# A change to a kernel

A Trainium2 kernel in Tile. Each change is traced through the code before it is run; then its result is given, and at the end why.

## The inputs

From the reference program:

~~~python
D_MODEL = 1024
BATCH = 1
SEQ = 1024
DEPTH = 1
DEC_BATCH = 8
DEC_SEQ = 1
PAST_LEN = 8192
PAGE_SIZE = 128
N_META = 16
D_MIX = D_MODEL
HG_WIDTH = D_MIX // 2
HG_HEAD_DIM = 128
HG_HEADS = HG_WIDTH // HG_HEAD_DIM
HG_CHUNK = 64
SSM_WIDTH = D_MIX - HG_WIDTH
SSM_HEAD_DIM = 64
SSM_HEADS = SSM_WIDTH // SSM_HEAD_DIM
SSM_GROUPS = 2
SSM_STATE = 128
SSM_CHUNK = 128
CONV_WIDTH = 4
CONV_DIM = SSM_WIDTH + 2 * SSM_GROUPS * SSM_STATE
D_FF = 2816
D_IN_PROJ = 4 * HG_WIDTH + SSM_WIDTH + CONV_DIM + SSM_HEADS
SPLITS = (HG_WIDTH, 2 * HG_WIDTH, 3 * HG_WIDTH, 4 * HG_WIDTH,
          4 * HG_WIDTH + SSM_WIDTH, 4 * HG_WIDTH + SSM_WIDTH + CONV_DIM)
EPS = 1e-6
kernel_name = 'hymba_hgrn2_mamba2_macaron_step'
_drawn_inputs = setup_inputs
def setup_inputs(seed: int = 0) -> dict:
    key = jax.random.key(seed)
    ks = jax.random.split(key, 32)
    f32 = jnp.float32
    def nrm(k, shape, scale):
        return scale * jax.random.normal(k, shape, f32)
    L = DEPTH
    dt0 = jnp.exp(jax.random.uniform(ks[20], (L, SSM_HEADS), f32, math.log(1e-3), math.log(1e-1)))
    return {
        'x_prompt': nrm(ks[0], (BATCH, SEQ, D_MODEL), 1.0),
        'x_sample': nrm(ks[1], (DEC_BATCH, DEC_SEQ, D_MODEL), 1.0),
        'state_hgrn': nrm(ks[2], (L, DEC_BATCH, HG_HEADS, HG_HEAD_DIM, HG_HEAD_DIM), 0.3),
        'state_ssm': nrm(ks[3], (L, DEC_BATCH, SSM_HEADS, SSM_HEAD_DIM, SSM_STATE), 0.1),
        'state_conv': nrm(ks[4], (L, DEC_BATCH, CONV_WIDTH - 1, CONV_DIM), 1.0),
        'meta_tokens': nrm(ks[5], (N_META, D_MODEL), 1.0),
        'lb_logits': nrm(ks[6], (L + 1, HG_WIDTH), 0.5),
        'norm_ffn1': 1.0 + nrm(ks[7], (L, D_MODEL), 0.02),
        'w_ffn1_gate': nrm(ks[8], (L, D_MODEL, D_FF), D_MODEL ** -0.5),
        'w_ffn1_up': nrm(ks[9], (L, D_MODEL, D_FF), D_MODEL ** -0.5),
        'w_ffn1_down': nrm(ks[10], (L, D_FF, D_MODEL), D_FF ** -0.5),
        'norm_mix': 1.0 + nrm(ks[11], (L, D_MODEL), 0.02),
        'w_in': nrm(ks[12], (L, D_MODEL, D_IN_PROJ), D_MODEL ** -0.5),
        'hg_norm': 1.0 + nrm(ks[13], (L, HG_WIDTH), 0.02),
        'conv_w': nrm(ks[14], (L, CONV_WIDTH, CONV_DIM), CONV_WIDTH ** -0.5),
        'conv_b': nrm(ks[15], (L, CONV_DIM), 0.01),
        'dt_bias': dt0 + jnp.log(-jnp.expm1(-dt0)),
        'a_log': jnp.log(jax.random.uniform(ks[21], (L, SSM_HEADS), f32, 1.0, 16.0)),
        'd_skip': 1.0 + nrm(ks[16], (L, SSM_HEADS), 0.1),
        'ssm_norm': 1.0 + nrm(ks[17], (L, SSM_WIDTH), 0.02),
        'w_out': nrm(ks[18], (L, D_MIX, D_MODEL), D_MIX ** -0.5),
        'norm_ffn2': 1.0 + nrm(ks[19], (L, D_MODEL), 0.02),
        'w_ffn2_gate': nrm(ks[22], (L, D_MODEL, D_FF), D_MODEL ** -0.5),
        'w_ffn2_up': nrm(ks[23], (L, D_MODEL, D_FF), D_MODEL ** -0.5),
        'w_ffn2_down': nrm(ks[24], (L, D_FF, D_MODEL), D_FF ** -0.5),
        'norm_final': 1.0 + nrm(ks[25], (D_MODEL,), 0.02),
    }
def setup_inputs(seed=0):
    import zlib
    import numpy as np
    out = dict(_drawn_inputs(seed))
    spreads = {}
    factors = {'norm_ffn1': 4.262,
     'hg_norm': 8.0,
     'conv_b': 4.043,
     'ssm_norm': 5.452,
     'norm_ffn2': 8.0,
     'norm_final': 2.804}
    for name, (base, spread) in spreads.items():
        noise = np.random.default_rng([zlib.crc32(name.encode()), seed]).standard_normal(out[name].shape)
        drawn = base * np.exp(spread * noise) if base else spread * noise
        out[name] = __import__('jax').numpy.asarray(drawn.astype(out[name].dtype))
    for name, factor in factors.items():
        out[name] = (out[name] * factor).astype(out[name].dtype)
    return out
~~~

## The kernel

This version passes the check below. Parts that the changes do not touch are left out, as marked.

~~~python
import math
from contextlib import ExitStack
import concourse.bass as bass
import concourse.tile as tile
from concourse import mybir
from concourse.masks import make_identity
from concourse._compat import with_exitstack
F32 = mybir.dt.float32
F32R = mybir.dt.float32r
U8 = mybir.dt.uint8
AF = mybir.ActivationFunctionType
ALU = mybir.AluOpType
# ... lines 13 to 22 left out
DFF = 2816
# ... lines 24 to 36 left out
class Pack:
    def __init__(self, K, tag="s"):
        self.K = K
        self.tag = tag
        self.left = 0
    def tile(self, shape, dt=F32):
# ... lines 43 to 45 left out
        if n > self.left:
            self.cur = self.K.slot(self.tag)
            self.left = SW
        t = self.cur[: shape[0], SW - self.left : SW - self.left + n]
        self.left -= n
# ... lines 51 to 55 left out
class Core:
# ... lines 57 to 62 left out
        self.tmp = ent(tc.tile_pool(name="tmp", bufs=2))
        self.sml = ent(tc.tile_pool(name="sml", bufs=2))
# ... lines 65 to 76 left out
        self.acc = self.banks_.enter_context(self.tc.tile_pool(name="acc", bufs=4 // n, space=PSUM))
# ... lines 78 to 89 left out
    def slot(self, tag, w=SW, dt=F32):
# ... lines 91 to 100 left out
        return self.acc.tile([P, 2, 512], F32, tag="acc", name=self.uid("acc"))
    def psum(self):
        assert not self.pairs
        return self.acc.tile([P, 512], F32, tag="acc", name=self.uid("acc"))
# ... lines 105 to 126 left out
    def mm3(self, ps, whi, wlo, xhi, xlo, first, last, more=False):
# ... lines 128 to 130 left out
        mm(ps, wlo, xhi, start=False, stop=last, skip_group_check=more)
    def rstd(self, out, ps, w, after=None):
# ... lines 133 to 161 left out
class Norm:
# ... lines 163 to 181 left out
    def begin(self, q, table=True):
        K = self.K
        if not self.spread and q // 2 not in self.rt:
            self.rt[q // 2] = K.t(2 * self.K.Q)
        ps = K.psm()
        K.nc.tensor.matmul(ps[:, :self.K.Q], K.ones[D], self.sq[q], start=True, stop=True)
        self.newton[q] = K.rstd(self.r(q), ps[:, :self.K.Q], self.K.Q, self.an if table else None)
    def end(self, q):
        self.begin(q)
# ... lines 191 to 235 left out
ORDER = (1, 6, 2, 5, 7, 3, 4)
class Blocks:
# ... lines 238 to 250 left out
    def sum_(self, p):
# ... lines 252 to 265 left out
    for c0, w in chunks:
        ps = K.psum()[:, :w]
        for k in range(KT):
            K.mm3(ps, wh[k], wl[k], K.xhi[k][:, c0 : c0 + w], K.xlo[k][:, c0 : c0 + w], k == 0, k == KT - 1)
        evac(c0, w, ps)
def proj_first(K, units):
    for c in CHUNKS:
        for wh, wl, evac in units:
            proj(K, wh, wl, evac, (c,))
class Fill:
    def __init__(self, K, units):
        self.K = K
        self.units = units
        self.done = set()
        self.jobs, self.period, self.n = [], 1, 0
        self.steps = self.run()
    def run(self):
        K = self.K
        def load(i):
            return [K.weights(w) for w in self.units[i][1]] if i < len(self.units) else None
        ahead = load(0)
        for i, (name, _, begin, seq) in enumerate(self.units):
            weights = ahead
            evs = begin()
            ahead = load(i + 1)
            for u, (c0, w) in seq:
                wh, wl = weights[u]
                ps = K.psum()[:, :w]
                for k in range(KT):
                    K.mm3(ps, wh[k], wl[k], K.xhi[k][:, c0 : c0 + w], K.xlo[k][:, c0 : c0 + w], k == 0, k == KT - 1)
                    if k == KT - 1:
                        evs[u](c0, w, ps)
                    yield
            self.done.add(name)
    def __call__(self, n):
        for _ in range(n):
            next(self.steps, None)
            self.n += 1
            if self.jobs and self.n % self.period == 0:
                self.jobs.pop(0)()
    def until(self, name):
        while name not in self.done:
            self(1)
class Steps:
    def __init__(self):
        self.steps = []
        self.at = {}
    def before(self, i, fn):
        self.at.setdefault(max(i, 0), []).append(fn)
    def add(self, mm, post=None):
        self.steps.append((mm, post))
    def run(self):
        for i, (mm, post) in enumerate(self.steps):
            for fn in self.at.pop(i, ()):
                fn()
            mm()
            if post:
                post()
        for i in sorted(self.at):
            for fn in self.at[i]:
                fn()
class Left:
    def __init__(self, K, srcs, n):
        self.K, self.n = K, n
        self.srcs = dict(zip((1, 7, 4, 2), srcs))
        self.raw, self.w = {}, {}
    def load(self, p):
        self.raw[p] = self.K.raw(self.n * P)
        self.K.nc.sync.dma_start(self.raw[p].rearrange("p (k c) -> p k c", k=self.n), self.srcs[p])
    def sum_(self, p):
        x, y, op = {5: (7, 4, ALU.add), 6: (5, 1, ALU.subtract), 7: (1, 7, ALU.subtract), 3: (2, 6, ALU.subtract)}[p]
        if p not in self.raw:
            self.raw[p] = self.K.raw(self.n * P)
        self.K.nc.vector.tensor_tensor(self.raw[p], self.raw[x], self.raw[y], op)
    def hi(self, p):
        self.w[p] = self.K.ws()
        self.K.nc.scalar.copy(self.w[p][:, : self.n * P], self.raw[p])
    def lo(self, p):
        w, t = self.n * P, self.w[p]
        self.K.nc.vector.tensor_sub(t[:, 512 : 512 + w], self.raw[p], t[:, :w].bitcast(F32))
# ... lines 346 to 357 stand in the diff
            for p, d in zip(ps, ds):
                S.before(s0 + d, lambda p=p, fn=fn: fn(p))
def product(K, ps, w, op, n, first, last, more=False):
    for k in range(n):
        ks = slice(k * K.Q, k * K.Q + K.Q)
        wh, wl = (w[:, o + k * P : o + k * P + P] for o in (0, 512))
        K.mm3(ps, wh, wl, op[0][:, ks], op[1][:, ks], first and k == 0, last and k == n - 1, more)
class Unit:
    def __init__(self, K, w, ops, n, post):
        self.K, self.w, self.ops, self.n, self.post = K, w, ops, n, post
        self.ps = {}
    def bank(self, p, cs, mis):
        b = {2: 1, 3: 5, 4: 7}.get(p, p)
        if (b, cs) not in self.ps:
            K = self.K
            if len(cs) == 2:
                self.ps[b, cs] = K.psum2()[:, :, :self.K.Q]
            else:
                self.ps[b, cs] = (K.psm() if mis and b == 7 else K.psum())[:, None, :self.K.Q]
        return self.ps[b, cs]
    def step(self, S, p, c, cs, mis=False):
        def mm():
            new = p in (1, 6, 5, 7)
            b = self.bank(p, cs, mis)
            product(self.K, b[:, cs.index(c)], self.w[p], self.ops[c][p], self.n, new, True, not new)
        S.add(mm, (lambda: self.post(p, slice(cs[0], cs[-1] + 1), self.bank(p, cs, mis))) if c == cs[-1] else None)
    def both(self, S):
        for p in ORDER:
            for c in range(2):
                self.step(S, p, c, (0, 1))
def halves(t):
    return t.rearrange("p (c t) -> p c t", c=2)
ORDER6 = (1, 6, 2, 5, 7, 4)
class Inner:
    def __init__(self, K, ops, op=None):
        self.K, self.ops = K, ops
        self.op = {} if op is None else op
        self.raw, self.w, self.ps = {}, {}, {}
        self.then, self.out = {}, {}
    def next(self):
        return Inner(self.K, self.ops, self.op)
    def half(self, c, h):
        n = 2 * self.K.Q
        return tuple(x[:, h * n : h * n + n] for x in self.ops[c].op[3])
    def operands(self):
        K, nc = self.K, self.K.nc
        n = 2 * K.Q
        t = K.slot("u", K.T)
        a, b, d = t[:, :n], t[:, n : 2 * n], K.slot("s", K.T)[:, :n]
        self.op.update({1: self.half(0, 0), 2: self.half(0, 1), 3: self.half(1, 1), 4: self.half(1, 0)})
        def whole(t, c, h):
            hi, lo = self.half(c, h)
            nc.vector.tensor_add(t, hi.bitcast(F32), lo.bitcast(F32))
        def cast(p, src):
            if p not in self.op:
                o = K.slot("s", K.T, F32R)
                self.op[p] = o[:, :n], o[:, n : 2 * n]
            nc.scalar.copy(self.op[p][0], src)
        def low(p, src):
            nc.vector.tensor_sub(self.op[p][1], src, self.op[p][0].bitcast(F32))
        sub = nc.vector.tensor_sub
        return [
            lambda: whole(a, 1, 0), lambda: whole(b, 0, 0), lambda: sub(b, a, b), lambda: cast(5, b), lambda: low(5, b),
            lambda: whole(d, 1, 1), lambda: sub(b, d, b), lambda: cast(6, b), lambda: low(6, b),
            lambda: sub(a, d, a), lambda: cast(7, a), lambda: low(7, a),
            lambda: whole(d, 0, 1), lambda: sub(b, d, b),
        ], [lambda: cast(4, b), lambda: low(4, b)]
    def begin(self, S, s0):
        K, nc = self.K, self.K.nc
        f, g = self.raw.pop(0), self.raw.pop(1)
        tmp = K.slot("u", K.T)
        s = tmp[:, :512]
        self.z, self.v = (tmp[:, 512 + i * K.Q : 512 + i * K.Q + K.Q] for i in range(2))
        def sums():
            nc.vector.tensor_add(s[:, :256], g[:, :256], g[:, 256:])
            nc.vector.tensor_sub(s[:, 256:], s[:, :256], f[:, :256])
        def sum7():
            nc.vector.tensor_sub(g[:, :256], f[:, :256], g[:, :256])
        def sum3():
            nc.vector.tensor_sub(f[:, 256:], f[:, 256:], s[:, 256:])
        def hi(i, src):
            self.w[i] = K.ws()
            nc.scalar.copy(self.w[i][:, : src.shape[1]], src)
        def lo(i, src):
            w = src.shape[1]
            nc.vector.tensor_sub(self.w[i][:, 512 : 512 + w], src, self.w[i][:, :w].bitcast(F32))
        for at, fn, *args in (
            (2, sums), (3, sum7), (5, hi, 0, f), (6, lo, 0, f), (6, sum3), (6, hi, 1, s), (7, lo, 1, s),
            (7, hi, 2, g), (8, lo, 2, g), (9, hi, 3, f[:, 256:]), (10, lo, 3, f[:, 256:]),
        ):
            S.before(s0 + at, lambda fn=fn, args=args: fn(*args))
# ... lines 449 to 461 left out
        w, (hi, lo) = self.w[i], self.op[p]
        for k in range(2):
            wh, wl = (w[:, x + k * P : x + k * P + P] for x in (o, 512 + o))
            ks = slice(k * K.Q, k * K.Q + K.Q)
            K.mm3(self.ps[b], wh, wl, hi[:, ks], lo[:, ks], new and k == 0, k == 1, not new)
    def post(self, p):
        nc = self.K.nc
        add = nc.vector.tensor_add
        z, v, x, y = self.z, self.v, self.out[0](), self.out[1]()
        ps = self.ps[{2: 1, 3: 5, 4: 7}.get(p, p)]
        if p == 1:
            nc.scalar.copy(z, ps)
        elif p == 6:
            add(v, ps, z)
            add(y, y, v[:, None, :].broadcast_to([P, 2, self.K.Q]))
            add(x[:, 1], x[:, 1], v)
        elif p == 5:
            add(y[:, 1], ps, y[:, 1])
        else:
            t = {7: y[:, 1], 2: x[:, 0], 3: x[:, 1], 4: y[:, 0]}[p]
            add(t, ps, t)
def pair(K, S, wg, wu, f, ops, spread, hid, late_r, first=None, inner=None):
    nc = K.nc
    fs = slice(f * P, f * P + P)
    s0 = len(S.steps)
    wait = late_r > 14
    tm = {}
    left = Left(K, [wg[:, 0:4, fs], wu[:, 0:4, fs], wu[:, 4:8, fs], wg[:, 4:8, fs]], 4)
    def temp(n, cs):
        if n not in tm:
            tm[n] = halves(K.t(2 * K.Q))
        return tm[n][:, cs]
    def times_r(n, i, cs, src=None):
        t = temp(n, cs)
        nc.vector.tensor_mul(t, t if src is None else src, spread.lanes(i, cs))
        return t
    def post(p, cs, b):
        if p == 1:
            nc.scalar.copy(temp("z", cs), b)
        elif p == 6:
            nc.vector.tensor_add(temp("v", cs), b, temp("z", cs))
        elif p == 2 and (f == 0 or wait and f == 1):
            nc.scalar.copy(temp("g0", cs), b)
        elif p == 2:
            t = times_r("g0", 0, cs, b)
            nc.scalar.activation(t, t, AF.Silu)
        elif p == 5:
            nc.vector.tensor_add(temp("x", cs), b, temp("v", cs))
        elif p == 7:
            nc.vector.tensor_add(temp("u1", cs), b, temp("x", cs))
            if inner:
                times_r("u1", 1, cs)
        elif p == 3:
            nc.vector.tensor_add(temp("g1", cs), b, temp("v", cs))
            if f == 0:
                return
            if wait and f == 1:
                silu(0, cs)
            silu(1, cs)
            times_r("u1", 1, cs)
        elif inner:
            t = temp("v", cs)
            nc.vector.tensor_add(t, b, t)
            tm["u0"] = tm["v"]
            times_r("u0", 0, cs)
            product_(0, cs)
        else:
            nc.vector.tensor_add(temp("u0", cs), b, temp("v", cs))
            if f == 0:
                return
            times_r("u0", 0, cs)
            for n in range(2):
                product_(n, cs)
    def silu(n, cs):
        t = times_r(f"g{n}", n, cs)
        nc.scalar.activation(t, t, AF.Silu)
    def product_(n, cs):
        if "h" not in tm:
            tm["h"] = True
            hid.append(K.slot("s", K.T))
# ... lines 542 to 548 stand in the diff
                for c in range(2):
                    unit.step(S, p, c, (0, 1))
        def keep():
            inner.raw[i] = left.raw[3]
        cs = slice(0, 2)
# ... lines 554 to 574 stand in the diff
        left.plan(S, s0, int(f == 1), 3 * int(f == 1))
        Unit(K, left.w, [o.op for o in ops], 4, post).both(S)
        return
    late = {}
    def post_first(p, cs, b):
        if p == 5:
            late[p] = b
        else:
            post(p, cs, b)
            if p == 6:
                post(5, cs, late[5])
    order = first(S, left)
    unit = Unit(K, left.w, [o.op for o in ops], 4, post_first)
    for ps_ in (order[:6], order[6:]):
        for c in range(2):
            for p in ps_:
                unit.step(S, p, c, (c,), True)
    cs = slice(0, 2)
    for i, (fn, *args) in enumerate(((silu, 0, cs), (silu, 1, cs), (times_r, "u0", 0, cs), (product_, 0, cs), (times_r, "u1", 1, cs), (product_, 1, cs))):
        S.before(s0 + late_r + i, lambda fn=fn, args=args: fn(*args))
FP = DFF // P // 2
DORDER = (1, 5, 6, 7, 3, 4, 2)
GROUPS = [(0, 4), (4, 4), (8, 3)]
class Hidden:
    def __init__(self, K):
        self.K = K
        self.d = {p: K.dram.tile([P, 2, FP, self.K.Q], F32, name=K.uid("hd")) for p in ORDER}
    def jobs(self, S, i, hid, e0, e1, inner):
        K = self.K
        t, b = {}, {}
        def block(n):
            return hid[n // 2][0][:, n % 2 * 2 * self.K.Q : n % 2 * 2 * self.K.Q + 2 * self.K.Q]
        def val(p):
            return b[p] if p in b else block({1: 0, 12: 1, 2: 2, 3: 3}[p])
        def sub(p, x, y):
            s = {5: 0, 6: 0, 7: 1, 4: 1}[p]
            if s not in t:
                t[s] = K.slot("s", self.K.T)
            o = (p in (6, 4)) * 2 * self.K.Q
            b[p] = t[s][:, o : o + 2 * self.K.Q]
# ... lines 615 to 625 stand in the diff
        op = [{}, {}]
        def load(g, c):
            i, n = GROUPS[g]
            op[c][g] = K.slot("u", n * self.K.Q, F32R), K.slot("u", n * self.K.Q, F32R)
            K.nc.sync.dma_start(op[c][g][1].bitcast(F32), self.d[p][:, c, i : i + n].rearrange("p n t -> p (n t)"))
        def hi(g, c):
            hi, lo = op[c][g]
            K.nc.scalar.copy(hi, lo.bitcast(F32))
        def lo(g, c):
            hi, lo = op[c][g]
            K.nc.vector.tensor_sub(lo, lo.bitcast(F32), hi.bitcast(F32))
        for (g, c), l, s in zip([(g, c) for g in range(3) for c in range(2)], *at):
            S.before(l, lambda g=g, c=c: load(g, c))
            S.before(s, lambda g=g, c=c: hi(g, c))
            S.before(s + 1, lambda g=g, c=c: lo(g, c))
        return op
def down(K, S, wdv, hidden, src, h, after):
    nc = K.nc
    s0 = len(S.steps)
    hs = []
    sums, w = {}, {}
    def tiles(j):
        for _ in range(2):
            h.append(K.slot("s", K.T))
            hs.append(h[-1].rearrange("p (c n t) -> p c n t", c=2, n=2))
    def residual(o, at):
        box = []
        def load():
            box.append(K.slot("u", K.T))
            nc.sync.dma_start(box[0], src(o))
        S.before(at - 8, load)
        S.before(at, lambda: nc.vector.tensor_add(h[o], h[o], box[0]))
    for o in range(KT):
        residual(o, s0 + 74 + 5 * o)
    def pieces(p, j, g, b, tag, late=0):
        i0, n = GROUPS[g]
        raw = {}
        def load(a):
            i, o = {11: (0, 0), 12: (1, 0), 21: (0, 1), 22: (1, 1)}[a]
            raw[a] = K.raw(n * P)
            nc.sync.dma_start(raw[a].rearrange("p (k c) -> p k c", k=n), wdv[:, 2 * i0 + i : 2 * (i0 + n) : 2, (2 * j + o) * P : (2 * j + o) * P + P])
        def val(x):
            return raw[x] if x in raw else sums[j, g]
        def sum_(x, y, op):
            if p == 5:
                if (j % 2, g) == (0, 0):
                    sums["slots"] = [K.slot("u", 1024) for _ in range(3)]
                sums[j, g] = sums["slots"][g][:, j % 2 * 512 : j % 2 * 512 + n * P]
            nc.vector.tensor_tensor(raw[22] if p == 7 else sums[j, g], val(x), val(y), op)
        def hi():
            src = val({1: 11, 7: 22, 4: 22, 2: 12}.get(p, 0))
            w[p, j, g] = K.ws() if tag is None else K.slot(tag, 1024, F32R)
            nc.scalar.copy(w[p, j, g][:, : n * P], src)
            box.append(src)
        def lo():
            t = w[p, j, g]
            nc.vector.tensor_sub(t[:, 512 : 512 + n * P], box[0], t[:, : n * P].bitcast(F32))
        box = []
        for a in {1: (11,), 5: (21, 22), 6: (11,), 7: (22,), 3: (12,), 4: (22,), 2: (12,)}[p]:
            S.before(b - 13, lambda a=a: load(a))
        if p in (5, 6, 7, 3):
            x, y = {5: (21, 22), 6: (0, 11), 7: (22, 0), 3: (12, 0)}[p]
            S.before(b - 9, lambda: sum_(x, y, ALU.add if p == 5 else ALU.subtract))
        S.before(b - 8 + late, hi)
        S.before(b - 7 + late, lo)
    def matmuls(p, j, g, c, op, ps):
        product(K, ps, w[p, j, g], op[c][g], GROUPS[g][1], g == 0, g == 2)
    def post(p, j, cs, b):
        if p == 1:
            tiles(j)
            for i in range(2):
                for n in range(2):
                    nc.scalar.mul(hs[2 * j + i][:, cs, n], b, 0.5)
            return
        for i, n in {5: ((0, 1), (1, 1)), 6: ((0, 1), (1, 0), (1, 1)), 7: ((1, 0), (1, 1)), 3: ((0, 1),), 4: ((1, 0),), 2: ((0, 0),)}[p]:
            t = hs[2 * j + i][:, cs, n]
            nc.vector.scalar_tensor_tensor(t, b, 0.5, t, ALU.mult, ALU.add)
        for i, n in {3: ((0, 1), (1, 1)), 4: ((1, 0),), 2: ((0, 0),)}.get(p, ()):
            if then:
                for c in range(cs.start, cs.stop):
                    then(2 * j + i, 2 * c + n)
    for a, p in enumerate(DORDER):
        b = s0 + 24 * a
        if a == 0:
            at = [b + k for k in (-14, -11, -11, -9, -9, -7)], [b + k for k in (-8, -7, -6, -5, -4, -2)]
        else:
            at = [b - 22 + 3 * m for m in range(6)], [b - 16 + 3 * m for m in range(6)]
        op = hidden.load(S, p, at)
        if a < 6:
            for j in range(KT // 2):
                box = []
                for g in range(3):
                    pieces(p, j, g, b + 6 * j + 2 * g, None)
                    for c in range(2):
                        def mm(p=p, j=j, g=g, c=c, op=op, box=box):
                            if not box:
                                box.append(K.psum2()[:, :, :K.Q])
                            matmuls(p, j, g, c, op, box[0][:, c])
                        S.add(mm, (lambda p=p, j=j, box=box: post(p, j, slice(0, 2), box[0])) if (g, c) == (2, 1) else None)
        else:
            S.before(b, lambda: K.banks(1))
            then = after(S, h, b - 48 + 24, b + 12, b + 24)
            for j in range(KT // 2):
                for g in range(3):
                    pieces(p, j, g, b + 3 * j + g, None if j < 2 else "u", (0, 0, 1, 2, 3, 4)[3 * j + g] if j < 2 else 0)
            for c in range(2):
                for j in range(KT // 2):
                    box = []
                    for g in range(3):
                        def mm(p=p, j=j, g=g, c=c, op=op, box=box):
                            if not box:
                                box.append(K.psum()[:, :K.Q])
                            matmuls(p, j, g, c, op, box[0])
                        S.add(mm, (lambda p=p, j=j, c=c, box=box: post(p, j, slice(c, c + 1), box[0][:, None])) if g == 2 else None)
def ffn(K, wg, wu, wd, ops, spread, src, first, after, late_r):
    NF = DFF // P
    wgv = wg.rearrange("(k p) c -> p k c", p=P)
    wuv = wu.rearrange("(k p) c -> p k c", p=P)
    wdv = wd.rearrange("(f p) c -> p f c", p=P)
    E = mybir.EngineType
    with K.tc.manual_schedule(engines={E.PE, E.DVE, E.Activation, E.SP}):
        S = Steps()
        S.before(14, lambda: K.banks(2))
        hidden = Hidden(K)
# ... lines 750 to 764 stand in the diff
                e.append(len(S.steps))
            hidden.jobs(S, i, hid, *([late_r + 6, max(late_r + 7, e[1])] if i == 0 else e), rec)
        h = []
        down(K, S, wdv, hidden, src, h, after)
        S.run()
    return h
def constants(K, a):
    nc = K.nc
    cst = K.const
    K.ident = cst.tile([P, P], F32, name="ident")
    make_identity(nc, K.ident)
    K.ones = {}
    for n in (1, D):
        K.ones[n] = cst.tile([P, P], F32, name=f"ones{n}")
        nc.vector.memset(K.ones[n], 1.0 / n)
    K.eps = cst.tile([P, 1], F32, name="eps")
    nc.vector.memset(K.eps, EPS)
    K.lna = cst.tile([P, 1], F32, name="lna")
    nc.vector.memset(K.lna, -math.log(2.0) / 3.0)
def parameters(K, a):
    nc = K.nc
    rows = {"norm_mix": 8, "norm_ffn2": 8, "conv_w": 32, "conv_b": 8, "hg_norm": 4, "ssm_norm": 4, "lb_logits": 8}
    off = {}
    n = 8
    prm = K.t(2 * P)
    nc.scalar.dma_start(prm[:8, P : 2 * P], a["norm_ffn1"].rearrange("l (k p) -> (l k) p", p=P))
    for name, r in rows.items():
        off[name] = (n, r)
        nc.gpsimd.dma_start(prm[n - 8 : n - 8 + r, :P], a[name].rearrange("l (k p) -> (l k) p" if len(a[name].shape) == 2 else "l j (k p) -> (l j k) p", p=P))
        n += r
    first = K.const.tile([P, 8], F32, name="col1")
    K.col = K.const.tile([P, n - 8], F32, name="col")
    K.pc = {name: K.col[:, o - 8 : o - 8 + r] for name, (o, r) in off.items()}
    K.pc["norm_ffn1"] = first
    def columns(dst, src):
        m = src.shape[0]
        ps = K.psm()
        nc.tensor.transpose(ps[:, :m], src, K.ident[:m, :m])
        nc.vector.tensor_copy(dst, ps[:, :m])
    return lambda: columns(first, prm[:8, P : 2 * P]), lambda: columns(K.col, prm[: n - 8, :P])
def constants_mix(K, a):
    nc = K.nc
    cst = K.const
    K.st, K.st0 = K.pack(), K.pack("u")
    K.tri = cst.tile([P, P], F32, name="tri")
    nc.gpsimd.affine_select(K.tri, K.ones[1], pattern=[[1, P]], compare_op=ALU.is_ge, fill=0.0, base=0, channel_multiplier=-1)
    K.mid = cst.tile([P, 32], U8, name="mid")
    for r in range(0, P, 32):
        nc.gpsimd.tensor_copy(K.mid[r : r + 32], K.ident[r : r + 32, r : r + 32])
    K.mask = {}
    for m in LEVELS[:5]:
        nb = 64 // m
        f = K.sml.tile([P, 64], F32, tag="mf", name=K.uid("mf"))
        fv = f.rearrange("p (b i) -> p b i", i=m)
        on = K.ones[1][:, :64].rearrange("p (b i) -> p b i", i=m)
        nc.gpsimd.affine_select(fv, on, pattern=[[-2 * m, nb], [0, m]], compare_op=ALU.is_ge, fill=0.0, base=0, channel_multiplier=1)
        nc.gpsimd.affine_select(fv, fv, pattern=[[2 * m, nb], [0, m]], compare_op=ALU.is_ge, fill=0.0, base=m - 1, channel_multiplier=-1)
        u = cst.tile([P, 16], U8, name=f"mask{m}")
        for r in range(0, P, 32):
            nc.gpsimd.tensor_copy(u[r : r + 32], f[r : r + 32, r // 2 : r // 2 + 16])
        K.mask[m] = u
    l0, l1 = K.pc["lb_logits"][:, 0:4], K.pc["lb_logits"][:, 4:8]
    e = K.st0.tile([P, 12])
    nc.vector.tensor_max(e[:, 8:12], l0, l1)
    nc.vector.tensor_sub(e[:, 0:4], l0, e[:, 8:12])
    nc.vector.tensor_sub(e[:, 4:8], l1, e[:, 8:12])
    nc.scalar.activation(e[:, 0:8], e[:, 0:8], AF.Exp)
    nc.vector.tensor_add(e[:, 8:12], e[:, 0:4], e[:, 4:8])
    nc.vector.reciprocal(e[:, 8:12], e[:, 8:12])
    K.lb = cst.tile([P, 4], F32, name="lb")
    K.oml = cst.tile([P, 4], F32, name="oml")
    nc.vector.tensor_mul(K.lb, e[:, 0:4], e[:, 8:12])
    nc.vector.tensor_scalar(K.oml, K.lb, -1.0, 1.0, ALU.mult, ALU.add)
    K.dtb = K.st.tile([P, 8])
    nc.sync.dma_start(K.dtb, a["dt_bias"].to_broadcast([P, 8]))
    K.an = K.st.tile([P, 8])
    nc.sync.dma_start(K.an, a["a_log"].to_broadcast([P, 8]))
    nc.scalar.activation(K.an, K.an, AF.Exp)
    nc.vector.tensor_scalar_mul(K.an, K.an, -1.0)
    K.dcol = K.st.tile([P, 4])
# ... lines 845 to 855 left out
class Input:
# ... lines 857 to 861 left out
        self.tiles = [(2 * Q * c + t0, min(P, 2 * Q - t0)) for c in range(2) for t0 in range(0, 2 * Q, P)]
# ... lines 863 to 865 left out
    def load(self, *tiles):
# ... lines 867 to 924 left out
    def rms(self):
# ... lines 926 to 928 left out
        for i, (t0, n) in enumerate(self.tiles):
# ... lines 930 to 948 left out
def ssm_project(K, a, o):
# ... lines 950 to 973 left out
    def unit(k):
        rt = K.slot("u", w=T + 3)
        nc.gpsimd.memset(rt[:, 0:3], 0.0)
        left = [3]
        def ev(c0, w, ps):
            nc.scalar.copy(rt[:, 3 + c0 : 3 + c0 + w], ps)
            left[0] -= 1
            if left[0] == 0:
# ... lines 982 to 1007 left out
def ssm_decay(K, dtT):
    nc = K.nc
    ps = K.psm()
    for c, (t0, n) in enumerate(CT):
# ... lines 1012 to 1049 left out
    last = small("last")
    nc.vector.tensor_copy(last[:, 0:72], pc_[:, 128:200])
    K.wdec = small("wdec")
    nc.vector.tensor_sub(K.wdec[:, 0:72], last[:, 0:72], K.cum[:, 0:72])
# ... lines 1054 to 1057 left out
    nc.scalar.activation(K.ecl[:, 0:72], last[:, 0:72], AF.Exp)
# ... lines 1059 to 1115 left out
        py = K.psm()
# ... lines 1117 to 1211 left out
def ssm_gate(K, a, g):
    nc = K.nc
    wv = a["w_in"][0].rearrange("(k p) c -> p k c", p=P)
    def begin():
        def evac(y):
            def ev(c0, w, ps):
                t = K.t(w)
                nc.scalar.activation(t, ps, AF.Silu)
                nc.vector.tensor_mul(y[:, c0 : c0 + w], y[:, c0 : c0 + w], t)
            return ev
        return [evac(K.y[2 * g + i]) for i in range(2)]
    return f"z{g}", [wv[:, :, C_Z + i * P : C_Z + (i + 1) * P] for i in (2 * g, 2 * g + 1)], begin, [(i, c) for c in CHUNKS_O for i in range(2)]
def ssm_norm(K, g, tag, fill):
# ... lines 1225 to 1237 left out
    for i, y in enumerate((ya, yb)):
        nc.vector.scalar_tensor_tensor(y, y, K.pc["ssm_norm"][:, 2 * g + i : 2 * g + i + 1], r, ALU.mult, ALU.mult)
def hgrn_unit(K, a, hd, x, u, later=None):
# ... lines 1241 to 1258 left out
    def begin():
        u[x] = K.slot("u", w=T - first)
        if x == "q":
            nc.gpsimd.memset(u[x][:, :NM], 0.0)
        if x == "f":
            u["k"] = K.slot("u", w=T)
        if later is not None:
            cs = slice(NM if x == "q" else 0, T - first)
            later.append(lambda: act(cs, u[x][:, cs]))
        return [ev]
    return f"{x}{hd}", [wv[:, :, col : col + P]], begin, [(0, c) for c in (CHUNKS_O if x in "qg" else CHUNKS)]
def hgrn_scan(K, a, o, hd, u, fill):
# ... lines 1271 to 1273 left out
        return K.sml.tile([r, w], F32, tag=tag, name=K.uid(tag), bufs=1)
# ... lines 1275 to 1291 left out
    for i, src in enumerate((q, f, kg)):
# ... lines 1293 to 1309 left out
    p8 = small("p8", 16, 16)
# ... lines 1311 to 1328 left out
    for li, m in enumerate(LEVELS):
# ... lines 1330 to 1366 left out
        fn = fp.tile([P, n])
        nc.vector.tensor_mul(fn, fv[:, :, 0], fv[:, :, 1])
        if m == 8:
            f16 = fn
        fe = fn
# ... lines 1372 to 1441 left out
def out_proj(K, a, h, part, ops, half, after=None):
# ... lines 1443 to 1459 left out
class Final:
# ... lines 1461 to 1463 left out
    def begin(self):
        K, n = self.K, self.n
        self.st = K.sml.tile([P, 4], F32, tag="ssq", name=K.uid("ssq"))
        self.yt = K.slot("u", D)
        self.ps = []
        for b in range(2):
            ps = K.psm()
            for k in range(4):
                K.nc.tensor.transpose(ps[:n, k * P : (k + 1) * P], self.h[4 * b + k][:, self.t0 : self.t0 + n], K.ident)
            K.nc.scalar.activation(self.yt[:n, 512 * b : 512 * b + 512], ps[:n], AF.Square, accum_out=self.st[:n, b : b + 1])
            self.ps.append(ps)
# ... lines 1475 to 1485 left out
class LastFinal:
    def __init__(self, K, o, h, nf, tiles):
        self.K, self.o, self.h, self.nf, self.tiles = K, o, h, nf, tiles
# ... lines 1489 to 1492 left out
    def first(self):
# ... lines 1494 to 1496 left out
        for j, i in enumerate(self.tiles):
# ... lines 1498 to 1502 left out
    def second(self):
        K, st = self.K, self.st
        self.ps = [K.psum(), K.psum(), K.psm()]
        for j, i in enumerate(self.tiles):
# ... lines 1507 to 1512 left out
    def third(self):
        K, st = self.K, self.st
        for j, i in enumerate(self.tiles):
# ... lines 1516 to 1519 left out
        for j, i in enumerate(self.tiles):
# ... lines 1521 to 1525 left out
def body(ctx, tc, a, o):
# ... lines 1527 to 1535 left out
    def before(S, i, *fns):
        for fn in fns:
            S.before(i, (lambda fn=fn: fn[0](*fn[1:])))
    def first1(S, w):
        o, e = ops
        x.load(0, 1, 2)
        K.keep_clock(14)
        w.load(1)
        x.load(3, 4)
        for p in (2, 7, 4):
            w.load(p)
        x.load(*range(5, 10))
        nc.scalar.preload_act_table_set("sqrt_and_others")
        columns1()
        for i in range(2):
            scaled, raw = x.place(i)
            K.keep_clock(4)
            for fn in (scaled, raw):
                fn(0)
                fn(1)
# ... lines 1556 to 1582 left out
        o.sum_(5)
        def tail():
            scaled, raw = x.place(9)
            for fn in (scaled, raw):
                fn(0)
                fn(1)
        before(S, 1, (o.cast, 5), (w.sum_, 5), (w.hi, 5), (o.sum_, 6), (x.store, 0), (columns,), (x.place_k, 0))
        before(S, 2, (o.low, 5), (o.cast, 6), (w.lo, 5), (w.sum_, 6), (w.hi, 6), (x.place_k, 1))
        before(S, 3, (o.low, 6), (o.sum_, 7), (w.lo, 6), (o.cast, 7), (w.sum_, 7), (w.sum_, 3), (w.hi, 7), (x.place_k, 2))
        before(S, 4, (o.low, 7), (w.lo, 7), (o.cast, 3), (w.hi, 3), (x.place_k, 3), (tail,))
        before(S, 5, (o.low, 3), (w.lo, 3), (e.cast, 1), (e.sum_, 5), (x.store, 1, (0,)), (x.place_k, 4), (x.place_k, 5))
        before(S, 6, (e.low, 1), (e.cast, 5), (o.sum_, 4), (x.place_k, 6), (x.place_k, 7))
        before(S, 7, (e.cast, 2), (e.low, 5), (e.low, 2), (e.sum_, 6), (x.store, 1, (1,)), (o.cast, 4), (e.cast, 6))
        before(S, 8, (o.low, 4), (e.sum_, 7), (e.low, 6), (e.cast, 7))
        before(S, 9, (e.sum_, 4), (e.low, 7), (e.cast, 3), (x.square, 9))
        before(S, 10, (e.low, 3), (e.cast, 4), (w.hi, 4), (w.lo, 4), (x.square, 0), (x.square, 1))
        before(S, 11, (e.low, 4), (x.square, 2))
        for i, n in enumerate((3, 5, 6, 7, 8)):
# ... lines 1601 to 1606 left out
    def after1(S, h, e3, e0, e1):
# ... lines 1608 to 1619 left out
        for q in (1, 3):
            S.before(e3 + q + 7, lambda q=q: nm.begin(q))
            S.before(e3 + q + 9, lambda q=q: nm.finish(q))
        S.before(e0, lambda: new_x(K))
        S.before(e0 + 2, lambda: nm.end(0))
        S.before(e0 + 2, lambda: x_mix(0))
        S.before(e0 + 2, lambda: x_mix(1))
        S.before(e0 + 3, lambda: spill(0))
        for i in range(3, 12):
            S.before(e0 + i, lambda: some(2))
        for q in (2, 3):
            if q == 2:
                S.before(e1, lambda: nm.end(2))
            S.before(e1, lambda q=q: x_mix(q))
        S.before(e1, lambda: some(99))
        S.before(e1, lambda: spill(1))
# ... lines 1636 to 1650 left out
    order = "q0 f0 v0 g0 q1 f1 v1 g1 z0 q2 f2 v2 g2 q3 f3 v3 z1 g3".split()
    raw = ("q0", "f0", "g0", "q1")
    K.y = K.xs[0:4]
    fill = Fill(K, [ssm_gate(K, a, int(n[1])) if n[0] == "z" else hgrn_unit(K, a, int(n[1]), n[0], us[int(n[1])], later if n in raw else None) for n in order])
    kept, opa = [], []
    with K.tc.manual_schedule(engines={mybir.EngineType.PE}):
        ssm_scan(K, a, o, fill)
        fill.until("g0")
        for fn in later[:3]:
            fn()
# ... lines 1661 to 1723 left out
    def first2(S, w):
        o, e = ops2
        for p in (1, 7, 4, 2):
            w.load(p)
        o.scaled(h, wn2, (1, 7))
        o.cast(1)
        o.sum_(5)
# ... lines 1731 to 1734 left out
        o.sum_(6)
# ... lines 1736 to 1738 left out
        o.sum_(7)
        o.cast(7)
        o.low(6)
        o.sum_(4)
# ... lines 1743 to 1747 left out
        for p in (5, 6, 7, 3):
            w.sum_(p)
# ... lines 1750 to 1753 left out
        e.sum_(5)
# ... lines 1755 to 1763 left out
        before(S, 3, (e.sum_, 6), (e.low, 2), (nf2.begin_half, 1))
        before(S, 4, (e.cast, 6), (e.sum_, 7))
        before(S, 5, (e.low, 6), (e.cast, 7))
        before(S, 6, (e.low, 7), (e.sum_, 4), (e.cast, 3))
# ... lines 1768 to 1772 left out
    def after3(S, h, e3, e0, e1):
# ... lines 1774 to 1778 left out
        for i, at in ((3, e3 + 6), (7, e3 + 11), (8, e3 + 16), (0, e0 + 1), (1, e0 + 3), (2, e0 + 5)):
            f = Final(K, o, h, nf, i)
            S.before(at, f.begin)
            S.before(at + 2, f.root)
            S.before(at + 3, f.end)
        last = LastFinal(K, o, h, nf, (4, 5, 6))
        S.before(e1 - 5, last.first)
        S.before(e1 - 2, last.second)
        S.before(e1, last.third)
# ... lines 1788 to 1804 left out
def kernel(**inputs):
# ... lines 1806 to 1815 left out
    for i, (name, shape) in enumerate(_OUTS):
# ... lines 1817 to 1821 left out
~~~

## The check

Each version is built for the chip and then run in the instruction-level simulator with its race detector on. The run must end, and the outputs must be finite and agree with the reference within bounds. A version can fail by a data race, a semaphore race, a deadlock, NaN or inf, wrong values, a read of memory that it has not written, or a refusal by the build. The simulator fills memory that was never written with NaN and refuses most reads of bytes that still belong to an earlier tile. Tile gives a tile its slot at its first write; tiles of one tag take their slots in the order in which the code first writes them, while other ready work may be reordered; a deadlock over slots is found when the kernel is built.

## Change 1, to the kernel above

~~~diff
--- before.py
+++ after.py
@@ -346,12 +346,11 @@
     def split(self, p):
         self.hi(p)
         self.lo(p)
-    def plan(self, S, s0, late, sums, order=ORDER, last=0):
-        n = len(order)
-        his = [2 * i - 4 + late + last * (i == n - 1) for i in range(n)]
+    def plan(self, S, s0, late, sums, order=ORDER, at=range(0, 14, 2)):
+        his = [i - 4 + late for i in at]
         for ps, ds, fn in (
-            ((1, 7, 4, 2), (-11, -11, -10, -10), self.load),
-            ((5, 6, 7, 3), [d + sums for d in (-7, -7, -6, -5)], self.sum_),
+            ((1, 7, 4, 2), (-10, -10, -9, -9) if sums == 2 else (-11, -11, -10, -10), self.load),
+            ((5, 6, 7, 3), [d + sums for d in (-7, -7, -6, -4 if sums == 2 else -5)], self.sum_),
             (order, his, self.hi),
             (order, [d + 1 for d in his], self.lo),
         ):
@@ -542,7 +541,7 @@
         nc.vector.tensor_mul(halves(hid[0][:, n * 2 * K.Q : n * 2 * K.Q + 2 * K.Q])[:, cs], temp(f"g{n}", cs), temp(f"u{n}", cs))
     if inner:
         i = f % 2
-        left.plan(S, s0, 0, 0, ORDER6, 2 * i)
+        left.plan(S, s0, 0, 2 * i, ORDER6, ((0, 2, 4, 6, 8, 12), (0, 4, 6, 8, 10, 14))[i])
         unit = Unit(K, left.w, [o.op for o in ops], 4, post)
         def both(*ps):
             for p in ps:
@@ -554,21 +553,24 @@
         def gate():
             tm["g1"] = tm["x"]
             silu(1, cs)
-        S.before(s0 - 4, keep)
+        S.before(s0, keep)
         inner.then[i] = (gate, lambda: product_(1, cs))
         inner.out[i] = lambda: temp("x", cs)
         if i == 0:
-            both(*ORDER6)
+            both(1, 6, 2, 5, 7)
+            inner.last = lambda: both(4)
             return
-        S.before(s0 + 1, lambda: inner.begin(S, s0))
-        both(1, 6, 2, 5, 7)
+        S.before(s0 + 3, lambda: inner.begin(S, s0 + 2))
+        both(1)
+        inner.last()
+        both(6, 2, 5, 7)
         inner.step(S, 1, 6)
         inner.step(S, 5, 7)
         both(4)
         inner.step(S, 2, 3)
         inner.step(S, 4)
         e = len(S.steps)
-        for at, fn in enumerate((inner.then[0][0], inner.then[1][0], inner.then[0][1], inner.then[1][1])):
+        for at, fn in ((0, inner.then[0][0]), (2, inner.then[1][0]), (3, inner.then[0][1]), (5, inner.then[1][1])):
             S.before(e + at, fn)
         return
     if not first:
@@ -615,11 +617,11 @@
             K.nc.vector.tensor_sub(b[p], val(x), val(y))
         def store(p):
             K.nc.sync.dma_start(self.d[p][:, :, i, :], halves(val(p)))
-        ats = (e0 + 1, e1 + 1, e1 + 3, e1 + 5) if not inner else (e1 + 4, e1 + 5, e1 + 7, e1 + 9) if i < FP - 1 else (e1 + 4, e1 + 5, e1 + 6, e1 + 7)
+        ats = (e0 + 1, e1 + 1, e1 + 3, e1 + 5) if not inner else (e1 + 4, e1 + 6, e1 + 8, e1 + 10) if i < FP - 1 else (e1 + 4, e1 + 6, e1 + 7, e1 + 8)
         for at, args in zip(ats, ((5, 12, 1), (6, 3, 5), (7, 3, 12), (4, 2, 6))):
             S.before(at, lambda args=args: sub(*args))
             S.before(at + 2, lambda p=args[0]: store(p))
-        for at, p in ((e0 + 2, 1), (e1 + (5 if inner else 1), 3), (e1 + 2, 2)):
+        for at, p in ((e0 + (6 if inner else 2), 1), (e1 + (7 if inner else 1), 3), (e1 + 2, 2)):
             S.before(at, lambda p=p: store(p))
     def load(self, S, p, at):
         K = self.K
@@ -750,15 +752,15 @@
         inner = Inner(K, ops)
         for i in range(NF // 2):
             hid, e = [], []
-            rec = inner.next() if i >= 2 else None
+            rec = inner.next() if i >= 3 else None
             if i == 1:
-                def operands(s0=len(S.steps)):
+                def operands(s0=len(S.steps) + 8):
                     made, late = inner.operands()
                     for n, fn in enumerate(made):
-                        S.before(s0 + 5 + 2 * n + n // 4, fn)
+                        S.before(s0 + 3 * n, fn)
                     for n, fn in enumerate(late):
-                        S.before(s0 + 36 + 2 * n, fn)
-                S.before(len(S.steps) + 4, operands)
+                        S.before(s0 + 56 + 3 * n, fn)
+                S.before(len(S.steps) + 7, operands)
             for f in (2 * i, 2 * i + 1):
                 hid.append([])
                 pair(K, S, wgv, wuv, f, ops, spread, hid[-1], late_r, first if f == 0 else None, rec)
~~~

### Trace

1. Hunks in order.
   - `Left.plan`: `late`/`last` arithmetic becomes an `at` list. For `sums == 2`, loads move to -10/-9 and `sum_(3)` to -4 plus 2.
   - `pair` with `inner`: passes `2 * i` as `sums` and a new `at` tuple.
   - `keep` moves to `s0`. The first unit's product 4 is deferred as `inner.last` and issued after the second unit's product 1. `inner.begin` shifts by 2, and the closing functions go to e+0, 2, 3, 5.
   - `Hidden.jobs`: later subtractions, and later stores of 1 and 3.
   - `ffn`: `Inner` is used from i = 3 instead of 2, with its operands spread over more steps.
   - Touched: raw slots, `K.ws()` slots, paired accumulators, "s"/"u" slots, temps from `K.t`, DRAM `hd` tiles.

2. Default `at=range(0, 14, 2)` gives `his = -4, -2, ..., 8 + late`, the old values. Non-inner pairs pass sums 0 or 3, never 2, so they keep their old times. Both printed `plan` calls fit the new signature.

3. Step numbers, with the first unit at 0.
   - First unit: products 1, 6, 2, 5, 7 at 0..9, so `s0'` = 10.
   - Second unit: 1' at 10-11, deferred 4 at 12-13, 6' at 14-15, 2' at 16-17, 5' at 18-19, 7' at 20-21, inner at 22 and 23, 4' at 24-25, inner at 26 and 27. The pair ends at 28.
   - This takes `inner.step` as one step each, which the old lead times (hi 4' at 8, product at 12) agree with.

4. Does the deferred product 4 meet a reused PSUM bank? `banks(2)` gives `bufs=4 // n` = 2 pair tiles. First writes: 1 in A, 6 in B, 5 in B after `post(6)`, 7 in A after 2 is evacuated, 1' in B after `post(5)`, then 4 adds into A, 6' in A after `post(4)`, 5' in A after 6' is evacuated, 7' in B after 2'. Product 4 is issued before 6', so the PE never waits on itself. `new` is false for 4, so no `first_mm`. By the Trainium skill's PSUM page, `first_mm` clears only the bank it writes; 1' lies in the other pair tile, so the bits set by 7 survive. Closed.

5. `inner.last = lambda: both(4)` closes over the first call's `unit`, `S` and `post`. The same `rec` object serves f = 2i and 2i+1, and i = 0 runs first. `post(4)` then writes the first pair's own `hid` list and its `v`. Names resolve.

6. Weight slots: is first-write order still use order?
   - First unit hi: -4, -2, 0, 2, 4, then 4 at 8. Second: 1' at 10-4 = 6, 6' at 10, 2' at 12, 5' at 14, 7' at 16, 4' at 20.
   - Writes 7(4), 1'(6), 4(8), 6'(10) match uses 8, 10, 12, 14.
   - Inner hi run at 17, 18, 19, 21, with 4' at 20: the old sequence, moved by 2 relative to `s0'` with its consumers. The lead of four steps is kept, so no more tiles are live than before.

7. Raw slots, where the count could deadlock.
   - New schedule: loads 1', 7' at 0 and 4', 2' at 1; sums 5', 6' at 5, 7' at 6, 3' at 8. The first unit releases 2 at 1, 5 at 3, 7 at 5, 4 at 9.
   - Live at step 1: 5, 7, 4, 3 plus four loads = 8. At 5, after lo 7: 4, 3, four loads, 5', 6' = 8. At 8, raw 1' is gone (lo at 7): 4, 3, 7', 4', 2', 5', 6', 3' = 8.
   - The old code also reached 8 at its steps 2, 5 and 7. The moved `sum_(3)` is what holds the count. Next pair: f's lo ends at 22, and the count stays at 7. No growth.

8. `keep` at `s0`: raw[3] is written at `s0 - 5` (first) or `s0' - 2` (second), before it. `begin` at `s0' + 3` pops both and registers its earliest job at `s0' + 4`, still ahead of the running step, so nothing is dropped by `self.at.pop(i, ())`.

9. Operands: the callback runs at L+7 (L = start of i = 1) and registers from L+8 on, ahead of it. Made jobs end at L+47; late ones are at L+64 and L+67. The risk is that `cast(4, b)` writes into `self.op[4]`, which is `half(1, 0)`, part of `ops[1].op[3]`. Does the now non-inner pair i = 2 still need it? For f = 5, s0 = L+42 and product 3 runs at L+52 and L+53, before L+64. Later pairs use `ORDER6`, which has no 3. The first inner product 4 is at L+56+27 = L+83, after the low part. Closed.

10. Slots held by the operands. The "u" tile [a, b] lives to L+67, and `begin`'s "u" tile is first written at L+70, so they do not overlap. For "s": near L+33 live are two `hid`, t0, t1, d, op 5, op 6 = 7; the old spacing had op 7 as well, 8. Around L+61: two `hid`, two t, three op = 7. No higher peak.

11. Temps: allocation order z, v, g0, x, u1, z', v', ... is unchanged. z' now precedes the release of v, giving 5 live, under the peak of 6 (x, u1, v', g0', x', u1'). After e, x and u1 go at e+3, the others at e+5; next z at e+1 and v at e+3 stay within 5.

12. Hidden blocks: are any stored before being written?
   - Block 1 comes from `product_(0)` after step e0+3; store at e0+6.
   - Block 12 at e1+3, `sub(5)` at e1+4. Block 3 at e1+5, `sub(6)` at e1+6, store 3 at e1+7. Block 2 after `s0'`+15, store at e1+2. Each precedes its reader.

13. Last pair against `down`: for i = 10, store 1 is at 10+6 = 16 from the pair start. Group 2 (index 8..10) loads at b-9 = 19 and b-7 = 21. The write is traced first, so Tile orders the load behind it. Product 5's group 2 loads at e1+14, its store at e1+6. `tiles(1)` comes after e1+11, with job stores ended by e1+10. Holds.

14. Gates: `gate` for the first at e reads its x, last changed at inner step 26. The second at e+2 follows the step at 27. `u1` is scaled in `post(7)`. No value is taken early.

15. Forecast: a pass. The riskiest new access is the late overwrite of `ops[1].op[3]`, closed by `S.before(s0 + 56 + 3 * n, fn)` coming after f = 5's product 3. What remains is the unprinted slot counts of raw, `ws` and `K.t`, where no peak grows by the counts above.

Verdict before the run: it passes the check (chance of passing: 86 in 100).

### Result

The version passed the check. It also gave the right result on a Trainium2 chip.

## Why change 1 passed

A near version deadlocked:

~~~text
DeadlockException: Deadlock detected!
Tile p8_1537_12084 (needed by I-12085, InstMemset from kernel.py::1313) is waiting for a slot of tag 'p8' of pool 'sml' (bufs=1); all of that tag's slots are held by p8_1379_10913.
Tile r_287_2003 (needed by I-2004, InstTensorTensor from kernel.py::339) is waiting for a slot of tag 'r' of pool 'tmp' (bufs=8); all of that tag's slots are held by r_256_1758, r_259_1776, r_269_1860, r_274_1923, r_275_1925, r_279_1947, r_280_1949, r_286_2001.
Tile acc_293_2056 (needed by I-2057, InstMatmult from kernel.py::129) is waiting for a slot of tag 'acc' of pool 'acc' (bufs=2); all of that tag's slots are held by acc_281_1951, acc_284_1984.
[cut]
~~~

From that version to this one:

~~~diff
--- before.py
+++ after.py
@@ -350,6 +350,6 @@
         his = [i - 4 + late for i in at]
         for ps, ds, fn in (
-            ((1, 7, 4, 2), (-11, -11, -10, -10), self.load),
-            ((5, 6, 7, 3), [d + sums for d in (-7, -7, -6, -5)], self.sum_),
+            ((1, 7, 4, 2), (-10, -10, -9, -9) if sums == 2 else (-11, -11, -10, -10), self.load),
+            ((5, 6, 7, 3), [d + sums for d in (-7, -7, -6, -4 if sums == 2 else -5)], self.sum_),
             (order, his, self.hi),
             (order, [d + 1 for d in his], self.lo),
@@ -542,5 +542,5 @@
     if inner:
         i = f % 2
-        left.plan(S, s0, 0, 0, ORDER6, ((0, 2, 4, 6, 8, 12), (0, 4, 6, 8, 10, 14))[i])
+        left.plan(S, s0, 0, 2 * i, ORDER6, ((0, 2, 4, 6, 8, 12), (0, 4, 6, 8, 10, 14))[i])
         unit = Unit(K, left.w, [o.op for o in ops], 4, post)
         def both(*ps):
@@ -554,5 +554,5 @@
             tm["g1"] = tm["x"]
             silu(1, cs)
-        S.before(s0 - 4, keep)
+        S.before(s0, keep)
         inner.then[i] = (gate, lambda: product_(1, cs))
         inner.out[i] = lambda: temp("x", cs)
~~~

The tight place is the raw-weight tag in `plan`. Deferring product 4 starts the second unit two steps earlier, at 10. With unchanged offsets its loads and sums move forward too, to steps at which the first unit's raws 7, 4 and 3 are still held.

With sums 0, the near version placed `sum_(5)` and `sum_(6)` for the second unit at step 3. After the lo of 5 freed one slot, 7, 4, 3, the four new loads and the new 5 filled all eight. `sum_(6)` needed a ninth, and the next release, the lo of 7 at step 5, comes later on the same engine. The message fits: `r_287_2003`, needed by `I-2004`, an InstTensorTensor from line 339, which is the `tensor_tensor` of `sum_` (by the count, `sum_(6)`), tag 'r', bufs=8, all held. The `acc` and `p8` waits are likely downstream.

Here `2 * i` moves those sums to step 5, where the lo of 7, registered in the earlier plan, runs first: six held, then eight. `-4 if sums == 2` puts `sum_(3)` at 8. At 7 it would precede the lo of the new 1, because `plan` registers sums before los, and need a ninth (not run). `S.before(s0, keep)` follows that later sum.

The deciding rule, slots taken at first write, comes from the check's text; the count of eight from the message. The chip run was right too.

The trace in hindsight. The forecast was right. Step 7 decided it: recounted, the held raws are 8 at step 1, 8 at step 5 after the lo of 7, and 8 at step 8, and the earlier code also peaked at 8. The message supplies the limit of eight, which the trace lacked. Step 7 credits the moved `sum_(3)`; the move of 5 and 6 to step 5 matters as much, as the near version shows. Step 3 took each `inner.step` as one step and step 4 left the inner banks uncounted; those lines are left out. Steps 6, 10 and 11 compared peaks without the printed slot counts. The result settles those doubts for building and simulation.

To carry over. When a change brings one unit's work forward against another's in a manual schedule, recount the live tiles of each tag step by step, including registration order within a step, and check that no in-order engine needs a slot which only its own later instruction frees.
